# Per-job row weights for half-tile expert jobs, and the two-step scatter of a half tile's output

A Trainium2 kernel in raw Bass, reviewed for correctness before it was run.

## The reference

~~~python
import math
import jax, jax.numpy as jnp
from jax import lax
import numpy as np
D_MODEL = 1024
BATCH = 1
SEQ = 1024
DEPTH = 2
POOL_WINDOWS = (2, 4, 8, 16)
N_POOL_GROUPS = 4
POOL_GROUP = D_MODEL // N_POOL_GROUPS
HEAD_DIM = 64
N_HEADS = D_MODEL // HEAD_DIM
N_KV_HEADS = 4
GROUP_SIZE = N_HEADS // N_KV_HEADS
N_BRANCH = 3
CMP_LEN = 32
CMP_STRIDE = 16
CMP_HIDDEN = 4 * HEAD_DIM
SLC_LEN = 64
N_SEL = 4
WINDOW = 256
Q_BLOCK = 128
FORCED_SCORE = 1.0e4
N_BUCKETS = 32
MAX_DISTANCE = 128
D_FF = (7 * D_MODEL) // 2
N_EXPERTS = 8
TOP_K = 2
EPS = 1e-6
NEG = -1e30
TINY = 1e-30
kernel_name = "yoco_pool_nsa_moe_hybrid"
def rmsnorm(x, g):
    xf = x.astype(jnp.float32)
    y = xf * lax.rsqrt(jnp.mean(xf * xf, axis=-1, keepdims=True) + EPS)
    return (y * g.astype(jnp.float32)).astype(x.dtype)
def masked_softmax(s, mask):
    s = jnp.where(mask, s, NEG)
    m = jnp.max(s, axis=-1, keepdims=True)
    p = jnp.where(mask, jnp.exp(s - m), 0.0)
    return p / jnp.maximum(jnp.sum(p, axis=-1, keepdims=True), TINY)
def rel_bucket(dist):
    n = jnp.maximum(dist, 0)
    max_exact = N_BUCKETS // 2
    nf = jnp.maximum(n, 1).astype(jnp.float32)
    large = max_exact + (jnp.log(nf / max_exact) / math.log(MAX_DISTANCE / max_exact)
                         * (N_BUCKETS - max_exact)).astype(jnp.int32)
    large = jnp.minimum(large, N_BUCKETS - 1)
    return jnp.where(n < max_exact, n, large)
def pool_mixer(h, w_grp, scale):
    B, S, D = h.shape
    hg = h.reshape(B, S, N_POOL_GROUPS, POOL_GROUP)
    csum = jnp.cumsum(hg.astype(jnp.float32), axis=1)
    t = jnp.arange(S)
    pooled = []
    for gi, w in enumerate(POOL_WINDOWS):
        c = csum[:, :, gi]
        prev = jnp.pad(c, ((0, 0), (w, 0), (0, 0)))[:, :S]
        cnt = jnp.minimum(t + 1, w).astype(jnp.float32)[None, :, None]
        pooled.append((c - prev) / cnt)
    pooled = jnp.stack(pooled, axis=2)
    diff = (pooled - hg.astype(jnp.float32)).astype(h.dtype)
    y = jnp.einsum('bsgc,gcd->bsgd', diff, w_grp).reshape(B, S, D)
    return y * scale
def swiglu(h, wg, wu, wd):
    return (jax.nn.silu(h @ wg) * (h @ wu)) @ wd
def moe(h, router, wg, wu, wd):
    B, S, D = h.shape
    xf = h.reshape(-1, D)
    logits = jnp.einsum('nd,de->ne', xf, router, preferred_element_type=jnp.float32)
    top_val, top_idx = lax.top_k(logits, TOP_K)
    gate = jax.nn.softmax(top_val, axis=-1)
    flat_e = top_idx.reshape(-1)
    order = jnp.argsort(flat_e)
    tok = order // TOP_K
    sizes = jnp.bincount(flat_e, length=N_EXPERTS).astype(jnp.int32)
    xs = xf[tok]
    hid = jax.nn.silu(lax.ragged_dot(xs, wg, sizes)) * lax.ragged_dot(xs, wu, sizes)
    ys = lax.ragged_dot(hid, wd, sizes) * gate.reshape(-1)[order][:, None].astype(h.dtype)
    return jnp.zeros_like(xf).at[tok].add(ys).reshape(B, S, D)
def build_shared_kv(x, norm_kv, w_kv, g_k, cmp_pos, cmp_w1, cmp_w2):
    B, S, _ = x.shape
    y = rmsnorm(x, norm_kv)
    kv = (y @ w_kv).reshape(B, S, 2 * N_BRANCH, N_KV_HEADS, HEAD_DIM)
    k_c, v_c, k_s, v_s, k_w, v_w = [kv[:, :, i] for i in range(2 * N_BRANCH)]
    nc = (S - CMP_LEN) // CMP_STRIDE + 1
    idx = np.arange(nc)[:, None] * CMP_STRIDE + np.arange(CMP_LEN)[None, :]
    def compress(z, pos, w1, w2):
        blocks = z[:, idx] + pos[None, None, :, None, :]
        blocks = blocks.transpose(0, 1, 3, 2, 4).reshape(B, nc, N_KV_HEADS, CMP_LEN * HEAD_DIM)
        return jax.nn.silu(blocks @ w1) @ w2
    k_cmp = rmsnorm(compress(k_c, cmp_pos[0], cmp_w1[0], cmp_w2[0]), g_k[0])
    v_cmp = compress(v_c, cmp_pos[1], cmp_w1[1], cmp_w2[1])
    nsb = S // SLC_LEN
    def to_blocks(z):
        return (z.reshape(B, nsb, SLC_LEN, N_KV_HEADS, HEAD_DIM)
                 .transpose(0, 3, 1, 2, 4).reshape(B, N_KV_HEADS, nsb, SLC_LEN * HEAD_DIM))
    k_slc = to_blocks(rmsnorm(k_s, g_k[1]))
    v_slc = to_blocks(v_s)
    pad = ((0, 0), (WINDOW, 0), (0, 0), (0, 0))
    k_win = jnp.pad(rmsnorm(k_w, g_k[2]), pad)
    v_win = jnp.pad(v_w, pad)
    return (k_cmp, v_cmp, k_slc, v_slc, k_win, v_win)
def nsa_mixer(h, w_qg, g_q, w_o, rel_bias, k_cmp, v_cmp, k_slc, v_slc, k_win, v_win):
    B, S, _ = h.shape
    HD = N_HEADS * HEAD_DIM
    G, R, DH = N_KV_HEADS, GROUP_SIZE, HEAD_DIM
    qg = h @ w_qg
    q = rmsnorm(qg[..., :HD].reshape(B, S, G, R, DH), g_q) * (DH ** -0.5)
    gates = jax.nn.sigmoid(qg[..., HD:].astype(jnp.float32)).reshape(B, S, G, R, N_BRANCH).astype(h.dtype)
    nc = k_cmp.shape[1]
    nsb = S // SLC_LEN
    n_sel = min(N_SEL, nsb)
    cmp_start = np.arange(nc) * CMP_STRIDE
    cmp_end = jnp.asarray(cmp_start + CMP_LEN - 1, dtype=jnp.int32)
    slc_start = np.arange(nsb) * SLC_LEN
    overlap = np.clip(np.minimum(cmp_start[:, None] + CMP_LEN, slc_start[None, :] + SLC_LEN)
                      - np.maximum(cmp_start[:, None], slc_start[None, :]), 0, None) / CMP_LEN
    cmp_to_slc = jnp.asarray(overlap, dtype=jnp.float32)
    bias_tab = rel_bias.astype(jnp.float32).reshape(N_BUCKETS, G, R)
    bias_tab_g = bias_tab.transpose(1, 0, 2)
    g_idx = jnp.arange(G)
    jb = jnp.arange(nsb)
    def block(qb):
        t0 = qb * Q_BLOCK
        tq = t0 + jnp.arange(Q_BLOCK)
        qblk = lax.dynamic_slice_in_dim(q, t0, Q_BLOCK, axis=1)
        gblk = lax.dynamic_slice_in_dim(gates, t0, Q_BLOCK, axis=1)
        dc = tq[:, None] - cmp_end[None, :]
        s = jnp.einsum('bqgrd,bcgd->bgrqc', qblk, k_cmp, preferred_element_type=jnp.float32)
        s = s + bias_tab[rel_bucket(dc)].transpose(2, 3, 0, 1)
        p_cmp = masked_softmax(s, dc >= 0)
        o_cmp = jnp.einsum('bgrqc,bcgd->bqgrd', p_cmp.astype(v_cmp.dtype), v_cmp)
        imp = jnp.einsum('bgrqc,cj->bqgj', p_cmp, cmp_to_slc)
        blk_q = tq // SLC_LEN
        valid = jb[None, :] <= blk_q[:, None]
        forced = (jb[None, :] == 0) | (jb[None, :] == blk_q[:, None]) | (jb[None, :] == blk_q[:, None] - 1)
        score = jnp.where(forced[None, :, None, :], FORCED_SCORE,
                          jnp.where(valid[None, :, None, :], imp, NEG))
        _, sel = lax.top_k(score, n_sel)
        sel_t = sel.transpose(0, 2, 1, 3)
        flat = sel_t.reshape(B, G, Q_BLOCK * n_sel)[..., None]
        ks = jnp.take_along_axis(k_slc, flat, axis=2).reshape(B, G, Q_BLOCK, n_sel, SLC_LEN, DH)
        vs = jnp.take_along_axis(v_slc, flat, axis=2).reshape(B, G, Q_BLOCK, n_sel, SLC_LEN, DH)
        pos = sel_t[..., None] * SLC_LEN + jnp.arange(SLC_LEN)
        ds = tq[None, None, :, None, None] - pos
        bias_s = bias_tab_g[g_idx[None, :, None, None, None], rel_bucket(ds)]
        s = jnp.einsum('bqgrd,bgqnld->bgrqnl', qblk, ks, preferred_element_type=jnp.float32)
        s = (s + bias_s.transpose(0, 1, 5, 2, 3, 4)).reshape(B, G, R, Q_BLOCK, n_sel * SLC_LEN)
        mask_s = (ds >= 0).reshape(B, G, 1, Q_BLOCK, n_sel * SLC_LEN)
        p = masked_softmax(s, mask_s).reshape(B, G, R, Q_BLOCK, n_sel, SLC_LEN)
        o_slc = jnp.einsum('bgrqnl,bgqnld->bqgrd', p.astype(vs.dtype), vs)
        kw = lax.dynamic_slice_in_dim(k_win, t0, Q_BLOCK + WINDOW, axis=1)
        vw = lax.dynamic_slice_in_dim(v_win, t0, Q_BLOCK + WINDOW, axis=1)
        kpos = t0 - WINDOW + jnp.arange(Q_BLOCK + WINDOW)
        dw = tq[:, None] - kpos[None, :]
        mw = (dw >= 0) & (dw < WINDOW) & (kpos[None, :] >= 0)
        s = jnp.einsum('bqgrd,bkgd->bgrqk', qblk, kw, preferred_element_type=jnp.float32)
        s = s + bias_tab[rel_bucket(dw)].transpose(2, 3, 0, 1)
        p = masked_softmax(s, mw)
        o_win = jnp.einsum('bgrqk,bkgd->bqgrd', p.astype(vw.dtype), vw)
        return gblk[..., 0:1] * o_cmp + gblk[..., 1:2] * o_slc + gblk[..., 2:3] * o_win
    out = lax.map(block, jnp.arange(S // Q_BLOCK))
    out = out.transpose(1, 0, 2, 3, 4, 5).reshape(B, S, HD)
    return out @ w_o
def setup_inputs(seed: int = 0) -> dict:
    key = jax.random.key(seed)
    ks = iter(jax.random.split(key, 32))
    f32 = jnp.float32
    def nrm(shape, fan_in):
        return jax.random.normal(next(ks), shape, f32) * (fan_in ** -0.5)
    def gain(shape):
        return 1.0 + 0.05 * jax.random.normal(next(ks), shape, f32)
    n_a = DEPTH // 2
    n_b = DEPTH - n_a
    n_dense = (DEPTH + 1) // 2
    n_moe = DEPTH // 2
    HD = N_HEADS * HEAD_DIM
    return {
        "x": jax.random.normal(next(ks), (BATCH, SEQ, D_MODEL), f32),
        "rel_bias": 0.5 * jax.random.normal(next(ks), (N_BUCKETS, N_HEADS), f32),
        "norm_mix": gain((DEPTH, D_MODEL)),
        "norm_ffn": gain((DEPTH, D_MODEL)),
        "pool_w": nrm((n_a, N_POOL_GROUPS, POOL_GROUP, POOL_GROUP), POOL_GROUP),
        "pool_scale": gain((n_a, D_MODEL)),
        "norm_kv": gain((D_MODEL,)),
        "w_kv": nrm((D_MODEL, 2 * N_BRANCH * N_KV_HEADS * HEAD_DIM), D_MODEL),
        "g_k": gain((N_BRANCH, HEAD_DIM)),
        "cmp_pos": 0.1 * jax.random.normal(next(ks), (2, CMP_LEN, HEAD_DIM), f32),
        "cmp_w1": nrm((2, CMP_LEN * HEAD_DIM, CMP_HIDDEN), CMP_LEN * HEAD_DIM),
        "cmp_w2": nrm((2, CMP_HIDDEN, HEAD_DIM), CMP_HIDDEN),
        "w_qg": nrm((n_b, D_MODEL, HD + N_BRANCH * N_HEADS), D_MODEL),
        "g_q": gain((n_b, HEAD_DIM)),
        "w_o": nrm((n_b, HD, D_MODEL), HD),
        "ffn_wg": nrm((n_dense, D_MODEL, D_FF), D_MODEL),
        "ffn_wu": nrm((n_dense, D_MODEL, D_FF), D_MODEL),
        "ffn_wd": nrm((n_dense, D_FF, D_MODEL), D_FF),
        "router": nrm((n_moe, D_MODEL, N_EXPERTS), D_MODEL),
        "moe_wg": nrm((n_moe, N_EXPERTS, D_MODEL, D_FF), D_MODEL),
        "moe_wu": nrm((n_moe, N_EXPERTS, D_MODEL, D_FF), D_MODEL),
        "moe_wd": nrm((n_moe, N_EXPERTS, D_FF, D_MODEL), D_FF),
    }
def reference(x, rel_bias, norm_mix, norm_ffn, pool_w, pool_scale, norm_kv, w_kv, g_k,
              cmp_pos, cmp_w1, cmp_w2, w_qg, g_q, w_o, ffn_wg, ffn_wu, ffn_wd,
              router, moe_wg, moe_wu, moe_wd):
    n_a = DEPTH // 2
    shared = None
    for layer in range(DEPTH):
        h = rmsnorm(x, norm_mix[layer])
        if layer < n_a:
            x = x + pool_mixer(h, pool_w[layer], pool_scale[layer])
        else:
            j = layer - n_a
            x = x + nsa_mixer(h, w_qg[j], g_q[j], w_o[j], rel_bias, *shared)
        h = rmsnorm(x, norm_ffn[layer])
        i = layer // 2
        if layer % 2 == 0:
            x = x + swiglu(h, ffn_wg[i], ffn_wu[i], ffn_wd[i])
        else:
            x = x + moe(h, router[i], moe_wg[i], moe_wu[i], moe_wd[i])
        if layer == n_a - 1:
            shared = build_shared_kv(x, norm_kv, w_kv, g_k, cmp_pos, cmp_w1, cmp_w2)
    return x
_drawn_inputs = setup_inputs
def setup_inputs(seed=0):
    import zlib
    import numpy as np
    out = dict(_drawn_inputs(seed))
    spreads = {}
    factors = {'norm_kv': 2.702, 'g_k': 4.384, 'g_q': 4.023}
    for name, (base, spread) in spreads.items():
        noise = np.random.default_rng([zlib.crc32(name.encode()), seed]).standard_normal(out[name].shape)
        drawn = base * np.exp(spread * noise) if base else spread * noise
        out[name] = __import__('jax').numpy.asarray(drawn.astype(out[name].dtype))
    for name, factor in factors.items():
        out[name] = (out[name] * factor).astype(out[name].dtype)
    return out
~~~

## The kernel before

This version failed with a data race:

~~~text
RaceCondition: Single-core race (core 0)
WRITE(job_weights) without proper synchronization with prior op WRITE(job_weights) which is DVE instruction #2983, but this WRITE is only synchronized with DVE instructions through #2982.
Prior Instruction I-24609 : DVE TensorCopy out=[dt.float32@job_weights_set:[[3, 128], [1, 3]]] in=[dt.float32@slot_weights_set:R[DVE_tmp_24612][[67, 128], [1, 3]]] 
Current Instruction I-24614 : DVE TensorCopy out=[dt.float32@job_weights_set+2:[[3, 128], [1, 1]]] in=[dt.float32@twice_weights_set:R[DVE_tmp_24619][[67, 128], [1, 1]]]  update:S[moe_row_weights]++1
~~~

Parts that the change does not touch are left out, as marked.

~~~python
import concourse.bass as bass
from concourse import mybir
from contextlib import ExitStack, contextmanager
F32, F32R, I32, U32 = mybir.dt.float32, mybir.dt.float32r, mybir.dt.int32, mybir.dt.uint32
ALU, ACT, AX = mybir.AluOpType, mybir.ActivationFunctionType, mybir.AxisListType
SEQ, TILES, EPS = 1024, 8, 1e-6
N_GRP, GRP = 4, 256
N_EXP = 8
N_HEADS, N_KV, DH = 16, 4, 64
N_BUCKETS = 32
NEG, LOWEST = -1e30, -3.0e38
NEAR, CB = 384, 120
VEC = NEAR + 16 * 128
MAX_JOBS, JOB_COUNT_AT, WIDTH_ENDS_AT, WIDTH_COUNTS_AT = 13, 56, 56, 63
JOB_WIDTHS, LONGEST, RECORD_WORDS = (128, 192, 224, 256, 320, 352, 384), 3, 70
JOB_SHAPES = ((1, 0), (1, 1), (2, 0), (2, 1), (3, 0))
ROUTE_AT, ROUTE_CONSTS = {}, 0
for _name, _len in (("down", N_EXP), ("base", N_EXP), ("record", MAX_JOBS + 1), ("index", LONGEST * N_EXP), ("skip", LONGEST * N_EXP),
                    ("limit", len(JOB_WIDTHS) * LONGEST * N_EXP), ("code", LONGEST * N_EXP), ("place", 128)):
    ROUTE_AT[_name] = (ROUTE_CONSTS, _len)
    ROUTE_CONSTS += _len
@contextmanager
def phase_semaphores(nc):
    taken = []
    def new(name):
        taken.append(nc.alloc_semaphore(name))
# ... lines 27 to 30 left out
P = 128
D = 1024
KT = D // P
FF = 3584
MT = FF // P
GROUP = 2
NG = MT // GROUP
SLOT_TILES = N_EXP * TILES
E_REC = 4
SEGMENTS = 7
# ... lines 41 to 43 left out
def swiglu_jobs(nc, name, wgu, wd, jobs, n_jobs, gather, put, stores, last_base, ident, widths, row_weights, double, s_doubled):
    CAP = -(-max(widths) // P)
    with ExitStack() as ctx:
        new_semaphore = ctx.enter_context(phase_semaphores(nc))
        def sb(n, shape, dt=F32):
            return ctx.enter_context(nc.sbuf_tensor(f"{name}_{n}", shape, dt))
        def sem(n):
            return new_semaphore(f"{name}_{n}")
        stage, gu_raw = sb("stage", [P, CAP, D]), [sb(f"gu_raw{r}", [P, 2 * D]) for r in range(4)]
        s_gu_loaded = [sem(f"gu_loaded{r}") for r in range(4)]
        RING = len(gu_raw)
# ... lines 55 to 69 left out
        ps = [ctx.enter_context(nc.psum_tensor(f"{name}_ps{b}", [P, 512], F32)) for b in range(8)]
# ... lines 71 to 79 left out
        s_ids, s_rows, s_hid_zeroed = sem("ids_loaded"), sem("rows_loaded"), sem("hid_zeroed")
        s_hid_tr, s_row_weights, s_last_seen = sem("hid_turned"), sem("row_weights"), sem("last_seen")
        s_tr, s_tr_hi, s_tr_lo = sem("tr_done"), sem("tr_hi_done"), sem("tr_lo_done")
        block = ctx.enter_context(nc.Block())
        def job_count(eng):
            return eng.value_load(n_jobs, min_val=2, max_val=MAX_JOBS)
        def field(eng, j, f, lo, hi):
            return eng.value_load(jobs[0:1, bass.ds(j * E_REC + f, 1)], min_val=lo, max_val=hi)
        def each_job(eng, body):
            with eng.Fori(0, job_count(eng)) as j:
# ... lines 90 to 116 left out
        def _(sp):
            def source(j):
                return field(sp, j, 0, 0, wd.shape[0] // FF - 1)
            def load_gate_up(ws, j, n, r, first=False):
                if not first:
                    sp.wait_ge(s_gu_lo, j * MT + n + (3 - RING))
                tile = n if not isinstance(n, int) or n < MT else n - MT
                sp.dma_start(gu_raw[r][:, :], wgu[bass.ds((ws * MT + tile) * P, P), :]).then_inc(s_gu_loaded[r], 16)
            def load_down(ws, j, q, b):
                sp.wait_ge(s_wd_lo, j * NG + q + 1)
                src = wd[bass.ds((ws * NG + q) * GROUP * P, GROUP * P), :]
                sp.dma_start(wd_raw[b][:, :, :], src.rearrange("(a p) d -> p a d", p=P)).then_inc(s_wd_loaded[b], 16)
            first = source(0)
# ... lines 130 to 133 left out
            IN_JOB = NG - RING // 2
# ... lines 135 to 150 left out
            for r in range(2, RING):
                sp.wait_ge(s_gu_loaded[r], gu_load_count(ended, r, r))
                sp.sem_inc(s_ring_done, 1)
        @block.gpsimd
        def _(pool):
# ... lines 156 to 159 left out
            def fetch(j):
                base = field(pool, j, 1, 0, last_base)
                gather(pool, j, base, stage, ids, s_ids, s_rows)
            fetch(0)
            double(pool)
            clear()
            def store_job(j):
                pool.memset(yacc[:, :, :], 0.0).then_inc(s_zeroed, 1)
                pool.wait_ge(s_tr, j * KT + KT)
                fetch(j + 1)
                base = field(pool, j, 1, 0, last_base)
                def tile_done(t, tiles):
                    unit = 12 // tiles
                    pool.wait_ge(s_yadded, j * 24 * NG + (24 * NG + unit * (2 * t + 2)))
                    pool.sem_inc(s_store_seen, 1)
                put(pool, j, base, yacc, s_stored, per_height, tile_done)
                pool.wait_ge(s_stored, j * (16 * stores) + 16 * stores)
                pool.sem_inc(s_store_seen, 1)
            each_job(pool, store_job)
        @block.scalar
        def _(act):
# ... lines 181 to 192 left out
            def one_job(j, W):
                def job(W):
# ... lines 195 to 209 left out
                    def wdhi(q, b):
                        Q = j * NG + q
# ... lines 212 to 243 left out
        def _(dve):
            dve.sem_inc(s_hid, 2)
            dve.sem_inc(s_yadded, 24)
            dve.sem_inc(s_gu_lo, 2)
            dve.sem_inc(s_wd_lo, 2)
            dve.sem_inc(s_hlo, 2)
            def tr_lo(j1):
                for k in range(KT):
                    dve.wait_ge(s_tr_hi, j1 * KT + (k + 1))
                    dve.tensor_tensor(ht_lo[:, k, :], ps[k % 4][:, 0:CAP * P], ht_hi[:, k, :], ALU.subtract).then_inc(s_tr_lo, 1)
            def split(j, n, s, r):
                dve.wait_ge(s_gu_hi, j * MT + n + 1)
                dve.tensor_tensor(gu_lo[s][:, :, :, :].rearrange("p a k c -> p (a k c)"), gu_raw[r][:, :],
                                  gu_hi[s][:, :, :, :].rearrange("p a k c -> p (a k c)"), ALU.subtract).then_inc(s_gu_lo, 1)
            split(0, 0, 0, 0)
            tr_lo(0)
            split(0, 1, 1, 1)
            dve.wait_ge(s_hid_zeroed, 4)
            def one_job(j, W):
                def job(W):
                    whole, half_tile = job_shape(W)
                    tiles = whole + half_tile
                    unit = 12 // tiles
                    def product(N, s):
                        dve.wait_ge(s_silu, N + 1)
                        dve.wait_ge(s_gu, N + 3)
                        dve.tensor_tensor(hid[s][:, 0:W], act_gate[s][:, 0:W],
                                          gate_ps[s][:, W:2 * W] if W == P else up_ps[s][:, 0:W], ALU.mult).then_inc(s_hid, 1)
                    def hidlo(N, s, b):
                        dve.wait_ge(s_hhi, N + 1)
                        if half_tile:
                            at = whole * P
                            dve.tensor_tensor(hid_lo[b][:, s, 0:at], hid[s][:, 0:at], hid_hi[b][:, s, 0:at], ALU.subtract)
                            dve.tensor_tensor(hid_hi[b][:, s, at + P // 2:W + P // 2], hid[s][:, at:W], hid_hi[b][:, s, at:W],
                                              ALU.subtract).then_inc(s_hlo, 1)
                            return
                        dve.tensor_tensor(hid_lo[b][:, s, 0:W], up_ps[s][:, 0:W] if W == P else hid[s][:, 0:W],
                                          hid_hi[b][:, s, 0:W], ALU.subtract).then_inc(s_hlo, 1)
                    def wdlo(q, b):
                        dve.wait_ge(s_wd_hi, j * NG + q + 1)
                        dve.tensor_tensor(wd_lo[b][:, :, :], wd_raw[b][:, :, :], wd_hi[b][:, :, :], ALU.subtract).then_inc(s_wd_lo, 1)
                    def add_y(q):
                        dve.wait_ge(s_zeroed, j + 1)
                        for u in range(2 * tiles):
                            t, h = u // 2, u % 2
                            dve.wait_ge(s_yready, (j * NG + q) * 24 + (48 + unit * (u + 1)))
                            dve.wait_ge(s_yadded, (j * NG + q) * 24 + unit * (u + 1))
                            part = yacc[:, t, h * 512:(h + 1) * 512]
                            dve.scalar_tensor_tensor(out=part, in0=y_ps[u % 4][:, :], scalar=row_weights[1][:, t:t + 1], in1=part,
                                                     op0=ALU.mult, op1=ALU.add).then_inc(s_yadded, unit)
                    def post_and_split(m, s, b, r, first=False):
                        product(j * MT + m, s)
                        if W == P and not first:
                            hidlo(j * MT + (m - 1), 1 - s, b if s else 1 - b)
                        split(j, m + 2, s, r % RING)
                        if W > P:
                            hidlo(j * MT + m, s, b)
                    base = field(dve, j, 1, 0, last_base)
                    dve.wait_ge(s_yadded, j * 24 * NG + 24)
                    dve.sem_inc(s_last_seen, 1)
                    if half_tile:
                        dve.wait_ge(s_doubled, 32)
                        dve.tensor_copy(row_weights[1][:, :], row_weights[0][:, bass.ds(base, LONGEST)])
                        dve.tensor_copy(row_weights[1][:, whole:whole + 1], row_weights[2][:, bass.ds(base + whole, 1)]).then_inc(s_row_weights, 1)
                    else:
                        dve.tensor_copy(row_weights[1][:, :], row_weights[0][:, bass.ds(base, LONGEST)]).then_inc(s_row_weights, 1)
                    post_and_split(0, 0, 0, 2, first=True)
                    wdlo(0, 0)
                    dve.wait_ge(s_row_weights, j + 1)
                    post_and_split(1, 1, 0, 3)
                    with dve.Fori(0, NG // 2 - 1) as it:
                        m = it * 4
                        post_and_split(m + 2, 0, 1, 0)
                        wdlo(it * 2 + 1, 1)
                        add_y(it * 2)
                        post_and_split(m + 3, 1, 1, 1)
                        post_and_split(m + 4, 0, 0, 2)
                        wdlo(it * 2 + 2, 0)
                        add_y(it * 2 + 1)
                        post_and_split(m + 5, 1, 0, 3)
                    post_and_split(MT - 2, 0, 1, 0)
                    wdlo(NG - 1, 1)
                    post_and_split(MT - 1, 1, 1, 1)
                    if W == P:
                        hidlo(j * MT + (MT - 1), 1, 1)
                    add_y(NG - 2)
                    tr_lo(j + 1)
                    add_y(NG - 1)
                job(W)
            each_width(dve, one_job)
        @block.tensor
        def _(pe):
            pe.sem_inc(s_gu, 2)
            pe.sem_inc(s_yready, 48)
            def transpose_rows(j1):
                pe.wait_ge(s_rows, j1 * 16 * CAP + 16 * CAP)
                for k in range(KT):
                    if k >= 4:
                        pe.wait_ge(s_tr_lo, j1 * KT + (k - 3))
                    for t in range(CAP):
                        last = pe.transpose(ps[k % 4][:, t * P:(t + 1) * P], stage[:, t, k * P:(k + 1) * P], ident)
                    last.then_inc(s_tr, 1)
            transpose_rows(0)
            def one_job(j, W):
                def job(W):
                    whole, half_tile = job_shape(W)
                    tiles = whole + half_tile
                    unit = 12 // tiles
                    def gate_up(n, s):
                        N = j * MT + n
                        pe.wait_ge(s_hid, N + 1)
                        if W == P:
                            pe.wait_ge(s_gu_hi, N + 1)
                            rows_by_weights(n, s)
                            return
                        pe.wait_ge(s_gu_lo, N + 3)
                        for half, (out, done) in enumerate(((gate_ps[s], s_gate), (up_ps[s], s_gu))):
                            for k in range(KT):
                                pe.matmul(out[:, 0:W], gu_hi[s][:, half, k, :], ht_hi[:, k, 0:W], start=(k == 0), stop=False)
                                pe.matmul(out[:, 0:W], gu_hi[s][:, half, k, :], ht_lo[:, k, 0:W], start=False, stop=False)
                                last = pe.matmul(out[:, 0:W], gu_lo[s][:, half, k, :], ht_hi[:, k, 0:W],
# ... lines 365 to 377 left out
                    def turn_hidden(n, s):
                        N = j * MT + n
# ... lines 380 to 386 left out
                    def down(q, b):
                        Q = j * NG + q
                        pe.wait_ge(s_hlo, Q * 2 + 4)
                        pe.wait_ge(s_wd_lo, Q + 3)
                        for u in range(2 * tiles):
# ... lines 392 to 395 left out
                            cols = slice(h * 512, (h + 1) * 512)
                            if t == whole:
                                high = slice(t * P, t * P + P // 2)
                                pe.matmul(out, hid_hi[b][:, 0, rows], wd_hi[b][:, 0, cols], start=True, stop=False)
# ... lines 400 to 424 left out
                    else:
                        pe.sem_inc(s_hid_tr, MT)
                    pe.wait_ge(s_hid, j * MT + MT + 2)
                    transpose_rows(j + 1)
# ... lines 429 to 431 left out
class Chain:
    def __init__(self, eng, sem, base):
        self.eng, self.sem, self.base, self.n = eng, sem, base, 0
    def step(self, instruction):
        self.n += 1
        instruction.then_inc(self.sem, 1)
        self.eng.wait_ge(self.sem, self.base + self.n)
def row_rstd(pool, chain, rstd, sums, width, minus_half):
    chain.step(pool.tensor_scalar(rstd, sums, 1.0 / width, EPS, ALU.mult, ALU.add))
# ... lines 441 to 453 left out
def pool_mixer(nc, x, gain_mix, gain_ffn, pool_scale, pool_w, bands, x_mid, h_rows, h_parts, identity, ident,
               k_gains, k_gain_dram, rel_bias, onehot, vec_dram, ffn_wgu, gu_raw, s_gu_loaded):
    NB1, NK = N_BUCKETS + 1, (2 * N_KV + 1) * DH
    with ExitStack() as ctx:
        new_semaphore = ctx.enter_context(phase_semaphores(nc))
        def sb(n, shape, dt=F32):
            return ctx.enter_context(nc.sbuf_tensor(f"pool_{n}", shape, dt))
        def sem(n):
            return new_semaphore(f"pool_{n}")
# ... lines 463 to 474 left out
        d_ps = [ctx.enter_context(nc.psum_tensor(f"pool_d{s}", [P, KT, P], F32)) for s in range(2)]
        y_ps = [ctx.enter_context(nc.psum_tensor(f"pool_y{s}", [P, D], F32)) for s in range(2)]
# ... lines 477 to 520 left out
        def _(pool):
            pool.memset(minus_half[:, :], -0.5).then_inc(s_half, 1)
            pool.wait_ge(s_half, 1)
            def rstd(n, rs, ss, i, sums_made, done):
                pool.wait_ge(sums_made, i + 1)
                pool.sem_inc(s_seen, 1)
                row_rstd(pool, Chain(pool, s_pool, n), rs[:, i:i + 1], ss[:, i:i + 1], D, minus_half[:, :]).then_inc(done, 1)
            for i in range(3):
# ... lines 529 to 647 left out
def dense_ffn(nc, h_rows, h_parts, gu_raw, s_gu_loaded, wgu, wd, hid_parts, wd_parts, x_mid, x1, ident, next_loads, x_parts, row_sums, row_scales,
              normed, s_x1_out):
    W = 512
    HK = KT // 2
    PAIRS = MT // 2
    ORDER = (1, 6, 5, 7, 2, 4, 3)
    SUM_NO = {5: 1, 6: 2, 7: 3, 3: 4}
    DOWN = (1, 2, 6, 5, 7, 3, 4)
    HID_PART = {1: 0, 2: 1, 4: 2, 5: 3, 6: 4, 7: 5, 3: 6}
    CHUNKS = 7 * SEGMENTS
    with ExitStack() as ctx:
        new_semaphore = ctx.enter_context(phase_semaphores(nc))
        def sb(stack, n, shape, dt=F32):
            return stack.enter_context(nc.sbuf_tensor(f"ffn_{n}", shape, dt))
        def sem(n):
            return new_semaphore(f"ffn_{n}")
# ... lines 664 to 688 left out
        ADDED = ((y_11, 0, 0, 0), (y_22, 1, 4, 1), (y_12, 0, 0, 1), (y_sum, 1, 4, 0))
        minus_half = sb(ctx, "minus_half", [P, 4])
        ps = [ctx.enter_context(nc.psum_tensor(f"ffn_ps{b}", [P, W], F32)) for b in range(8)]
# ... lines 692 to 1136 left out
def project_heads(nc, h_rows, xt_lo, w_kvq, w_gate, k_gain, ident, qkv, kt_dram, qt_dram, gates, raw, w_lo1,
                  side_loads, late_loads, first_sum, gains, ss, rs, normed, s_raw_first, s_gain, s_x1_out):
    C, NC = 512, 5
    HK = KT // 2
    NG3 = 3 * N_HEADS
    STEPS, HEAD_STEPS = NC * TILES, range(TILES, NC * TILES)
    with ExitStack() as ctx:
        new_semaphore = ctx.enter_context(phase_semaphores(nc))
        def sb(n, shape, dt=F32):
            return ctx.enter_context(nc.sbuf_tensor(f"kvq_{n}", shape, dt))
        def sem(n):
            return new_semaphore(f"kvq_{n}")
# ... lines 1149 to 1164 left out
        acc = [ctx.enter_context(nc.psum_tensor(f"kvq_acc{b}", [P, C], F32)) for b in range(4)]
        t_ps = [ctx.enter_context(nc.psum_tensor(f"kvq_t{s}", [P, KT, P], F32)) for s in range(2)]
# ... lines 1167 to 1231 left out
        def _(pool):
            pool.memset(minus_half[:, :], -0.5).then_inc(s_half, 1)
            pool.wait_ge(s_half, 1)
            def row_scale(i):
                pool.wait_ge(s_sq, i - 3)
                pool.sem_inc(s_seen, 1)
                row_rstd(pool, Chain(pool, s_pool, i - 4), rs[:, i:i + 1], ss[:, i:i + 1], D, minus_half[:, 0:1]).then_inc(s_rs, 1)
            def store(n):
# ... lines 1240 to 1245 left out
            def head_scale(n):
                m, k = n - TILES, head_count(n)
                pool.wait_ge(s_hsum, m + 1)
                pool.sem_inc(s_seen, 1)
                row_rstd(pool, Chain(pool, s_pool, TILES // 2 + m), hs[m % 2][:, 0:k], hs[m % 2][:, 0:k], DH,
                         minus_half[:, 0:k]).then_inc(s_hrs, 1)
# ... lines 1252 to 1343 left out
        def _(dve):
# ... lines 1345 to 1363 left out
            def copy_raw(n):
# ... lines 1365 to 1368 left out
                dve.wait_ge(s_out_made, n + 1)
                dve.sem_inc(s_free, 1)
            def copy_values(n):
                dve.wait_ge(s_hsq, n - TILES + 1)
                dve.wait_ge(s_ot[n % 2], 16 * (n // 2))
                dve.tensor_copy(ot[n % 2][:, 0:C // 2], acc[n % 4][:, C // 2:C]).then_inc(s_out_made, 1)
            def scale_heads(n):
# ... lines 1376 to 1381 left out
                dve.wait_ge(s_scaled, m + 1)
                dve.sem_inc(s_free, 1)
                if n < 3 * TILES:
                    dve.tensor_tensor(nrm_heads(s, heads), nrm_heads(s, heads), kg[:, n // TILES - 1:n // TILES, :].to_broadcast([P, heads, DH]), ALU.mult).then_inc(s_norm, 1)
                else:
                    dve.sem_inc(s_norm, 1)
            def sum_heads(n):
                m, heads = n - TILES, head_count(n)
# ... lines 1390 to 1512 left out
def compress_keys(nc, zrow, first_w1, pos, w1, w2, kc_gain, ident, kct, vc, gates, load_q):
    NBL = 64
    with ExitStack() as ctx:
        new_semaphore = ctx.enter_context(phase_semaphores(nc))
        def sb(n, shape, dt=F32):
            return ctx.enter_context(nc.sbuf_tensor(f"cmp_{n}", shape, dt))
        def sem(n):
            return new_semaphore(f"cmp_{n}")
        MP = SEQ // 2
# ... lines 1522 to 1534 left out
        t_ps = [ctx.enter_context(nc.psum_tensor(f"cmp_t{s}", [P, MP], F32)) for s in range(4)]
        h_ps = [ctx.enter_context(nc.psum_tensor(f"cmp_h{s}", [P, N_KV, NBL], F32)) for s in range(2)]
        o_ps = [ctx.enter_context(nc.psum_tensor(f"cmp_o{s}", [NBL, N_KV, DH], F32)) for s in range(2)]
# ... lines 1538 to 1545 left out
        K_OUT, K_NORM, K_TURN = 1, 4, 12
# ... lines 1547 to 1630 left out
        def _(pe):
# ... lines 1632 to 1649 left out
            for z in range(2):
                for l in range(16):
# ... lines 1652 to 1661 left out
                    elif z == 0:
                        pe.wait_ge(s_h, 2)
                        pe.sem_inc(s_h_step, 1)
                    if z == 1 and l == K_OUT:
                        outputs(0)
# ... lines 1667 to 1681 left out
def attend(nc, qkv, kt_dram, qt, load_q, s_q, ot, s_ot_out, kt, kct, vc, gates, win, cmpb, sel_const, row_valid, ident, ot_dram, first_sum, shared,
           p_slc, first_out_weights):
    with ExitStack() as ctx:
        new_semaphore = ctx.enter_context(phase_semaphores(nc))
        def sb(n, shape, dt=F32):
            return ctx.enter_context(nc.sbuf_tensor(f"att_{n}", shape, dt))
        def sem(n):
            return new_semaphore(f"att_{n}")
        R = N_HEADS // N_KV
        NBL, NSB = 64, 16
# ... lines 1692 to 1705 left out
        s_ps = [ctx.enter_context(nc.psum_tensor(f"att_s{s}", [P, SEQ], F32)) for s in range(2)]
        t_ps = [ctx.enter_context(nc.psum_tensor(f"att_t{s}", [P, R, P], F32)) for s in range(2)]
        o_ps = [ctx.enter_context(nc.psum_tensor(f"att_o{s}", [P, 512], F32)) for s in range(2)]
# ... lines 1709 to 1717 left out
        CMP_AT, MIN_AT, LESS_AT, EXP_AT, SUM_AT, SHARE_AT, GROUP_AT, BLOCK_AT, TOP_AT, PICK_AT = (4, 6, 8, 10), 12, 14, 15, 17, 19, 21, 23, 25, 27
# ... lines 1719 to 2085 left out
def project_out(nc, ot_rows, w_o, x1, gain, router_gain, router, ident, x2_rows, h_rows, consts, before, token_ids, jobs, slot_ids, slot_to,
                slot_weights, shared, s_wo_first, s_ot_out):
    C, HK = 512, KT // 2
    E3 = LONGEST * N_EXP
    NR, NW = MAX_JOBS + 1, len(JOB_WIDTHS)
    with ExitStack() as ctx:
        new_semaphore = ctx.enter_context(phase_semaphores(nc))
        def sb(n, shape, dt=F32):
            return ctx.enter_context(nc.sbuf_tensor(f"out_{n}", shape, dt))
        def sem(n):
            return new_semaphore(f"out_{n}")
# ... lines 2097 to 2118 left out
        in_tile, tile_ids = sb("in_tile", [P, 2, 2, P], F32R), sb("tile_ids", [P, 2, 2, 3, SLOT_TILES], F32R)
        left, above = sb("left", [P, N_EXP, LONGEST]), sb("above", [P, NW, E3])
        level, height, code, key, order = (sb(n, [P, E3]) for n in ("level", "height", "code", "key", "order"))
        square, at = sb("square", [P, E3, E3]), sb("at", [P, NR, E3])
        record, record_i, ends = sb("record", [P, NR]), sb("record_i", [P, NR], I32), sb("ends", [P, 2 * NW])
        free = sb("free", [P, SLOT_TILES])
        acc = [ctx.enter_context(nc.psum_tensor(f"out_acc{s}", [P, D], F32)) for s in range(2)]
        t_ps = ctx.enter_context(nc.psum_tensor("out_t", [P, KT, P], F32))
        small = ctx.enter_context(nc.psum_tensor("out_small", [P, 3, N_EXP], F32))
        id_ps = ctx.enter_context(nc.psum_tensor("out_id", [P, 3, SLOT_TILES], F32))
# ... lines 2129 to 2185 left out
        def _(pool):
            pool.memset(minus_half[:, :], -0.5).then_inc(s_half, 1)
            pool.memset(ones[:, :], 1.0).then_inc(s_one, 1)
            pool.memset(jobs[:, :], 0).then_inc(s_spare, 1)
            pool.memset(slot_ids[:, SLOT_TILES:SLOT_TILES + LONGEST], 0).then_inc(s_spare, 1)
            pool.memset(slot_to[:, SLOT_TILES:SLOT_TILES + LONGEST], SEQ).then_inc(s_spare, 1)
            pool.memset(slot_weights[:, SLOT_TILES:SLOT_TILES + LONGEST], 0.0).then_inc(s_spare, 1)
            pool.wait_ge(s_half, 1)
            pool.wait_ge(s_spare, 4)
# ... lines 2195 to 2207 left out
            for i in range(TILES):
                pool.wait_ge(s_sq, i + 1)
                pool.sem_inc(s_seen, 1)
                row_rstd(pool, Chain(pool, s_rstd, i), rs[:, i:i + 1], ss[:, i:i + 1], D, minus_half[:, :]).then_inc(s_rs, 1)
                if i >= 1:
# ... lines 2213 to 2255 left out
        def _(dve):
# ... lines 2257 to 2300 left out
            def place_rows(i):
                dve.wait_ge(s_pos, i + 1)
                dve.tensor_tensor(place[:, :], pos_ps, const("base"), ALU.add).then_inc(s_taken, 1)
                dve.wait_ge(s_taken, i + 1)
                do(place_hot[:, :, :], chosen[:, i, :, :], mid(place[:, :], 2), ALU.mult)
# ... lines 2306 to 2351 left out
            flat = left[:, :, :].rearrange("p e c -> p (e c)")
            do(left[:, :, :], last(total_ps, LONGEST), const("skip").rearrange("p (e c) -> p e c", c=LONGEST), ALU.subtract)
            do(above[:, :, :], mid(flat, NW), const("limit").rearrange("p (n e) -> p n e", e=E3), ALU.is_gt)
            reduce(level[:, :], above[:, :, :].rearrange("p n e -> p e n"))
# ... lines 2356 to 2460 left out
def trunk(nc, x, onehot, rel_bias, gain_mix0, gain_ffn0, gain_ffn1, pool_w, pool_scale, chunk_gains, w_kvq, w_gate, k_gains,
          cmp_pos, cmp_w1, cmp_w2, w_o, ffn_wgu, ffn_wd, router_gain, router, moe_wgu, moe_wd, bands, identity, win_mask,
          sel_const, row_valid, route_const, before, token_ids, out):
    def dram(name, shape, dt=F32):
        return nc.dram_tensor(name, shape, dt, kind="Internal").ap()
# ... lines 2466 to 2473 left out
    with ExitStack() as whole:
        def sb(stack, name, shape, dt=F32):
            return stack.enter_context(nc.sbuf_tensor(name, shape, dt))
        ident_t = sb(whole, "ident", [P, P])
        ident = ident_t[:, :]
        k_gain_dram = dram("k_gain_dram", [1, (2 * N_KV + 1) * DH])
        ot, s_ot_out = [sb(whole, f"att_ot{s}", [P, 2, P]) for s in range(2)], [nc.alloc_semaphore(f"ot_out{s}") for s in range(2)]
        first_sum, shared = sb(whole, "first_sum", [P, 2 * D]), sb(whole, "shared", [P, 2 * D])
        s_gu_first = [nc.alloc_semaphore(f"gu_first{s}") for s in range(2)]
        s_raw_first, s_gain, s_wo_first = (nc.alloc_semaphore(n) for n in ("raw_first", "chunk_gain", "wo_first"))
        s_x1_out = [nc.alloc_semaphore(f"x1_out{n}") for n in range(4)]
        gu_raw = [first_sum[:, :], shared[:, :]]
        gains = sb(whole, "chunk_gains_sb", [P, 6, KT])
        row_sums, row_scales = (sb(whole, n, [P, TILES]) for n in ("row_sums", "row_scales"))
        fore = whole.enter_context(ExitStack())
        h_rows = sb(fore, "h_rows", [P, TILES, D])
        parts = fore.enter_context(ExitStack())
# ... lines 2491 to 2505 left out
        with ExitStack() as att:
# ... lines 2507 to 2514 left out
            s_q = [nc.alloc_semaphore(f"queries{s}") for s in range(2)]
# ... lines 2516 to 2521 left out
                first_w1 = [half.rearrange("p k n -> p (k n)").rearrange("p (l n) -> p l n", n=2 * P) for half in raw]
                def compress_inputs(sp, done):
                    for z in range(2):
                        rows = qkv[:, z * 256:(z + 1) * 256].rearrange("(m p l) (g d) -> p m g l d", p=P, l=2, d=DH)
                        for m in range(SEQ // 2 // P):
                            for l in range(2):
                                sp.dma_start(zrow[z][:, m, :, l, :], rows[:, m, :, l, :]).then_inc(done, 16)
                    for half in range(2):
                        sp.dma_start(first_w1[half], cmp_w1[0].rearrange("(l p) n -> p l n", p=P)[:, 8 * half:8 * half + 8, :]
                                     ).then_inc(done, 16)
                    return 18
                project_heads(nc, h_rows[:, :, :], xt_lo, w_kvq, w_gate, k_gain_dram[:, 0:2 * N_KV * DH], ident, qkv, kt_dram, qt_dram, gates, raw, w_lo1,
                              lambda sp, m, parts, done: bias_tables(sp, m, parts, bias_vec, win, win_mask, cmpb, done),
                              compress_inputs, first_sum, gains, row_sums, row_scales, normed, s_raw_first, s_gain, s_x1_out)
                compress_keys(nc, zrow, first_w1, cmp_pos, cmp_w1, cmp_w2, k_gain_dram[:, 2 * N_KV * DH:(2 * N_KV + 1) * DH],
                              ident, kct, vc, gates, load_q)
            kt = sb(att, "kt", [P, 2 * N_KV, 2, SEQ], F32R)
            attend(nc, qkv, kt_dram, qt, load_q, s_q, ot, s_ot_out, kt, kct, vc, gates, win, cmpb, sel_const, row_valid, ident, ot_dram, first_sum, shared,
                   p_slc, first_out_weights)
        jobs = sb(whole, "jobs", [1, RECORD_WORDS], I32)
        slot_ids, slot_to = (sb(whole, n, [P, SLOT_TILES + LONGEST], U32) for n in ("slot_ids", "slot_to"))
        slot_weights = sb(whole, "slot_weights", [P, SLOT_TILES + LONGEST])
        job_to, job_weights = sb(whole, "job_to", [P, LONGEST], U32), sb(whole, "job_weights", [P, LONGEST])
        twice_weights = sb(whole, "twice_weights", [P, SLOT_TILES + LONGEST])
        s_doubled = nc.alloc_semaphore("moe_doubled")
        project_out(nc, ot_dram, w_o, x1, gain_ffn1, router_gain, router, ident, out, h_moe, route_const, before, token_ids, jobs,
                    slot_ids, slot_to, slot_weights, shared, s_wo_first, s_ot_out)
        def expert_rows(pool, j, base, stage, ids, s_ids, s_rows):
            pool.tensor_copy(ids[:, :], slot_ids[:, bass.ds(base, LONGEST)]).then_inc(s_ids, 1)
            pool.wait_ge(s_ids, j + 1)
            pool.sem_inc(s_ids_seen, 1)
            for t in range(LONGEST):
                pool.indirect_dma_start(out=stage[:, t, :], out_offset=None, in_=h_moe,
                                        in_offset=bass.IndirectOffsetOnAxis(ap=ids[:, t:t + 1], axis=0)).then_inc(s_rows, 16)
        s_ids_seen = nc.alloc_semaphore("ids_seen")
        s_taken, s_put_seen = (nc.alloc_semaphore(f"moe_{n}") for n in ("taken", "put_seen"))
        spare = dram("spare", [LONGEST, LONGEST])
        low, high = slice(0, P // 2), slice(P // 2, P)
        def double(pool):
            for side in (low, high):
                pool.dma_start(twice_weights[side, :], slot_weights[low, :]).then_inc(s_doubled, 16)
        def add_to_output(pool, j, base, yacc, s_stored, per_height, tile_done):
            pool.tensor_copy(job_to[:, :], slot_to[:, bass.ds(base, LONGEST)]).then_inc(s_taken, 1)
            pool.wait_ge(s_taken, j + 1)
            pool.sem_inc(s_put_seen, 1)
            def add_tiles(shape):
                whole, half_tile = shape
                tiles = whole + half_tile
                for t in range(whole):
                    tile_done(t, tiles)
                    pool.indirect_dma_start(out=out, out_offset=bass.IndirectOffsetOnAxis(ap=job_to[:, t:t + 1], axis=0),
                                            in_=yacc[:, t, :], in_offset=None, bounds_check=SEQ - 1, oob_is_err=False,
                                            compute_op=ALU.add).then_inc(s_stored, 16)
                if half_tile:
                    tile_done(whole, tiles)
                    for n, side in enumerate((low, high)):
                        if n:
                            pool.wait_ge(s_stored, j * (16 * (LONGEST + 1)) + 16 * (whole + 1))
                        pool.indirect_dma_start(out=out, out_offset=bass.IndirectOffsetOnAxis(ap=job_to[low, whole:whole + 1], axis=0),
                                                in_=yacc[side, whole, :], in_offset=None, bounds_check=SEQ - 1, oob_is_err=False,
                                                compute_op=ALU.add).then_inc(s_stored, 16)
                for t in range(tiles + half_tile - 1, LONGEST):
                    pool.dma_start(spare[t:t + 1, :], ident_t[0:1, 0:LONGEST]).then_inc(s_stored, 16)
            per_height(pool, j, add_tiles)
        swiglu_jobs(nc, "moe", moe_wgu, moe_wd, jobs, jobs[0:1, JOB_COUNT_AT:JOB_COUNT_AT + 1], expert_rows, add_to_output, LONGEST + 1,
                    SLOT_TILES - 2, ident, JOB_WIDTHS, row_weights=(slot_weights, job_weights, twice_weights),
                    double=double, s_doubled=s_doubled)
_INS = ["x", "onehot", "rel_bias", "gain_mix0", "gain_ffn0", "gain_ffn1", "pool_w", "pool_scale", "chunk_gains", "w_kvq", "w_gate",
        "k_gains", "cmp_pos", "cmp_w1", "cmp_w2", "w_o", "ffn_wgu", "ffn_wd", "router_gain", "router", "moe_wgu", "moe_wd", "bands",
        "identity", "win_mask", "sel_const", "row_valid", "route_const", "before", "token_ids"]
def rel_bucket(dist):
    import math
    import numpy as np
    n = np.maximum(dist, 0)
    exact = N_BUCKETS // 2
    nf = np.maximum(n, 1).astype(np.float32)
    large = exact + (np.log(nf / np.float32(exact)) / np.float32(math.log(128 / exact)) * np.float32(N_BUCKETS - exact)).astype(np.int32)
    return np.where(n < exact, n, np.minimum(large, N_BUCKETS - 1))
def shape_constants():
    import numpy as np
    f = np.float32
    hot = np.zeros((N_BUCKETS + 1, VEC), f)
    def put(first, dist):
        last = N_BUCKETS - 1
        for c, (d, b) in enumerate(zip(dist, rel_bucket(dist))):
            if d < 0:
                hot[N_BUCKETS, first + c] = 1
            elif b != last:
                hot[b, first + c], hot[last, first + c] = -1, 1
    put(0, 255 - np.arange(3 * P - 1))
    for r in range(16):
        put(NEAR + r * P, r - 16 * (np.arange(P - 1) - 63) - 31)
    s, t = np.arange(P)[:, None], np.arange(P)[None, :]
    bands = np.zeros((P, 3, N_GRP, P), f)
    for g, w in enumerate((2, 4, 8, 16)):
        inside = (t - s >= 0) & (t - s < w)
        bands[:, 0, g] = inside / np.minimum(t + 1, w).astype(f) - (s == t)
        bands[:, 1, g] = inside / f(w) - (s == t)
        bands[:, 2, g] = (t + P - s < w) / f(w)
    nsb = SEQ // 64
    sel = np.zeros((P, 2 * TILES + 1, nsb), f)
    blk = np.arange(nsb)[None, :]
    for i in range(TILES):
        own = 2 * i + np.arange(P)[:, None] // 64
        sel[:, i] = np.where((blk >= 1) & (blk <= own - 2), 0, -8)
        sel[:, TILES + i] = (blk == 0) | (blk == own) | (blk == own - 1)
    sel[:, 2 * TILES] = nsb - np.arange(nsb)
    e3 = LONGEST * N_EXP
    route = {
        "down": N_EXP - np.arange(N_EXP), "base": SEQ * np.arange(N_EXP), "record": np.arange(MAX_JOBS + 1), "index": np.arange(e3),
        "skip": np.tile(JOB_WIDTHS[-1] * np.arange(LONGEST), N_EXP), "limit": np.repeat((0, *JOB_WIDTHS[:-1]), e3),
        "code": 4096 * np.repeat(np.arange(N_EXP), LONGEST)
        + 16 * (TILES * np.repeat(np.arange(N_EXP), LONGEST) + np.tile(JOB_WIDTHS[-1] // P * np.arange(LONGEST), N_EXP)),
        "place": np.arange(P),
    }
    rc = np.zeros((P, ROUTE_CONSTS), f)
    for name, (a, n) in ROUTE_AT.items():
# ... lines 2639 to 2644 left out
def kernel(x, rel_bias, norm_mix, norm_ffn, pool_w, pool_scale, norm_kv, w_kv, g_k, cmp_pos, cmp_w1, cmp_w2, w_qg, g_q,
# ... lines 2646 to 2676 left out
    for name in _INS:
        v = np.ascontiguousarray(arrays[name])
        ins[f"in_{name}"] = v
        args.append(nc.dram_tensor(f"in_{name}", v.shape, mybir.dt.from_np(v.dtype), kind="ExternalInput").ap())
    out = nc.dram_tensor("out_x", [SEQ, D], F32, kind="ExternalOutput").ap()
# ... lines 2682 to 2685 left out
~~~

## The change

A mixture-of-experts job whose width ends in a half tile takes the weights of its whole tiles from `slot_weights` and the weights of its last tile from `twice_weights`, where both partition halves hold the same 64 values. The change gives each of the two copies its own columns of `job_weights`, so that the two Vector writes are disjoint. On the GpSimd side, the wait between the scatter of the low half and that of the high half is followed by a `sem_inc`, as the other waits ahead of indirect DMAs are. Both edits keep the half-tile path ordered without a further wait on the Vector engine.

~~~diff
--- before.py
+++ after.py
@@ -302,9 +302,9 @@
                     dve.wait_ge(s_yadded, j * 24 * NG + 24)
                     dve.sem_inc(s_last_seen, 1)
                     if half_tile:
                         dve.wait_ge(s_doubled, 32)
-                        dve.tensor_copy(row_weights[1][:, :], row_weights[0][:, bass.ds(base, LONGEST)])
+                        dve.tensor_copy(row_weights[1][:, 0:whole], row_weights[0][:, bass.ds(base, whole)])
                         dve.tensor_copy(row_weights[1][:, whole:whole + 1], row_weights[2][:, bass.ds(base + whole, 1)]).then_inc(s_row_weights, 1)
                     else:
                         dve.tensor_copy(row_weights[1][:, :], row_weights[0][:, bass.ds(base, LONGEST)]).then_inc(s_row_weights, 1)
                     post_and_split(0, 0, 0, 2, first=True)
@@ -2576,8 +2576,9 @@
                     tile_done(whole, tiles)
                     for n, side in enumerate((low, high)):
                         if n:
                             pool.wait_ge(s_stored, j * (16 * (LONGEST + 1)) + 16 * (whole + 1))
+                            pool.sem_inc(s_put_seen, 1)
                         pool.indirect_dma_start(out=out, out_offset=bass.IndirectOffsetOnAxis(ap=job_to[low, whole:whole + 1], axis=0),
                                                 in_=yacc[side, whole, :], in_offset=None, bounds_check=SEQ - 1, oob_is_err=False,
                                                 compute_op=ALU.add).then_inc(s_stored, 16)
                 for t in range(tiles + half_tile - 1, LONGEST):
~~~

## The check

The check is the build for the chip, then a run in the instruction-level simulator with its race detector on. The run must end, and the outputs must be finite and agree with the reference within bounds. The ways it can end:

A. it passes
B. a data race: two accesses to the same memory (SBUF, PSUM or DRAM) that nothing orders, a PSUM bank conflict among them
C. a semaphore race: a wait that different increments can meet, or an increment or clear that is not ordered with a wait and can change what the wait sees
D. deadlock or hang: instructions wait on each other for ever, whether the build finds the cycle, the simulator stops, or the run times out
E. NaN or inf turns up in an output or on the way
F. wrong values: finite, but they differ from the reference by more than the check allows
G. a read of memory that was never written or still holds another tile's data, or an access out of bounds
H. the build refuses the kernel: no space, an operand or instruction that the hardware rules do not allow, or a check of the builder such as low-precision accumulation
I. the chip stops the program with an error

## The review, before the run

**The reported race.** The old first copy wrote columns 0 to 2 and the second rewrote column `whole`, with nothing between them. Now the first writes `row_weights[1][:, 0:whole]` and the second `whole:whole + 1`. The half-tile shapes in `JOB_SHAPES` are (1,1) and (2,1), so the pairs are {0},{1} and {0,1},{2}. They are disjoint, and `whole` is never 0.

**Columns no longer written.** For (1,1), column 2 keeps old or unwritten bytes. `add_y` is the only visible reader and uses `t = u // 2` with `u < 2 * tiles`, so it reads columns 0 and 1 only.

**Readers of the first copy.** It carries no increment; only the second does `then_inc(s_row_weights, 1)`. The detector speaks of being synchronized with DVE instructions "through #2982", so completion counts cumulatively along the engine. `dve.wait_ge(s_row_weights, j + 1)` therefore covers both copies. Each branch increments once per job, so the count is j + 1. The wait precedes the first `add_y`.

**Write after read across jobs.** Job j starts with `dve.wait_ge(s_yadded, j * 24 * NG + 24)`. The semaphore starts at 24 and gains 2·tiles·unit = 24 per group, with unit 12, 6 or 4. The wait thus needs every `add_y` of the previous job, so all old readers have finished.

**Source bounds.** `base` is at most 62 and the tables have 67 columns. `ds(base, whole)` ends by 64 and `ds(base + whole, 1)` by 65. `twice_weights` is filled by two DMAs of 16 each, and `dve.wait_ge(s_doubled, 32)` needs both.

**Scatter counts.** With `LONGEST` = 3, each shape must issue four DMAs:
- (1,0): 1 + 3 spare.
- (1,1): 1 + 2 + 1 spare.
- (2,0): 2 + 2 spare.
- (2,1): 2 + 2 + 0 spare.
- (3,0): 3 + 1 spare.

All give 64, matching `j * (16 * stores) + 16 * stores`. The middle wait asks for `j*64 + 16 * (whole + 1)`, exactly the sum of all DMAs issued so far in this job. No other increments can meet it, and it cannot hang.

**Low and high halves.** Both add into the same rows of `out` through `job_to[low, ...]`. The Trainium skill's page on DMA says an accumulating DMA loses updates if another access to the same bytes lands in between, and that only the completion semaphore orders two DMAs. The middle wait supplies that order. The added `pool.sem_inc(s_put_seen, 1)` raises a semaphore on which no visible line waits, so a different count per shape is harmless.

**`tile_done`.** After the last group's step 2t+1, `s_yadded` is `j*24*NG + 24*NG + unit*(2t+2)`, which is the awaited value.

**Rest of the half-tile path.** The old run stopped at the job's start, so the later half-tile lines may never have run under the detector.
- `hidlo` puts the residual in `hid_hi[b][:, s, at + 64:W + 64]`. For W = 320 that is 320 to 384, within three tiles, and it does not overlap the `at:W` it reads.
- One increment after two writes is enough by the cumulative rule. The PE waits `Q * 2 + 4`, which is 2 + 2(Q+1).
- Later Scalar writes of that region should be ordered through the PE's reads, but those lines are hidden.
- The first matmul of the half tile uses `start=True` on `out`. If `rows` spans 128 columns, all partitions of the bank are written before `add_y` reads them.

**Numerics.** Low partitions should hold high-part products and high partitions the residual times `wd_hi`. Both are scaled by the same weight from `twice_weights`, and the two scatters add them. The algebra is consistent.

**Least trusted place.** The hidden remainder of `down` for `t == whole`, together with the hidden Scalar waits that guard `hid_hi`, deserves the least trust. No visible line contradicts them.

Chances: A 68%, B 13%, C 5%, D 3%, E 1%, F 6%, G 2%, H 1%, I 1%.

Forecast: A

## The result

The version passed the check. It also gave the right result on a Trainium2 chip.

## Why

**The two Vector copies.** The earlier run failed because `row_weights[1][:, :]` wrote columns 0 to 2 and the next copy wrote `whole:whole + 1`. The report shows the second write at `job_weights_set+2`, so it came from the shape (2,1). It also shows that the detector does not take Vector program order as ordering two overlapping writes.

The new first copy writes `0:whole`. For (1,1) the two copies write {0} and {1}; for (2,1) they write {0, 1} and {2}. With no shared element there is nothing left to order between the two copies. Writing `0:tiles` would have brought the overlap back at column `whole`.

**The readers.** Only the second copy carries `.then_inc(s_row_weights, 1)`, and `dve.wait_ge(s_row_weights, j + 1)` stands before the first `add_y`. The report counts synchronization "through" an instruction number, so an increment on the later copy covers the earlier one; the pass agrees. With the increment on the first copy, this wait would no longer cover the second (not run); a longer path through other engines might still do so, since `down` waits on `s_hlo`, which Vector raises after both copies, and `add_y` waits on `s_yready`.

Column 2 is no longer written for (1,1). `add_y`, the one printed reader, does not read it either: `u` runs to `2 * tiles` = 4, so `t = u // 2` is 0 or 1.

**Reuse by the next job.** `dve.wait_ge(s_yadded, j * 24 * NG + 24)` waits for every earlier add. The semaphore starts at 24, and each group adds 2 · tiles · unit = 24 for unit 12, 6 or 4. With `NG` = 14, a job adds 336 whatever its shape.

**The source columns.** `base` is at most `SLOT_TILES - 2` = 62, so the reads end by column 65 of 67. `dve.wait_ge(s_doubled, 32)` needs both DMAs of `double`, 16 each.

**The two halves of the last tile.** Both scatters add into the rows named by `job_to[low, whole:whole + 1]`. The Trainium skill's page "DMA: Bandwidth & Descriptors" says that an accumulating DMA reads its destination and writes it later, and that a write landing in between is lost. It names the earlier DMA's semaphore as the order to use.

The wait asks for `16 * (whole + 1)` beyond the 64 · j of finished jobs. That is every DMA issued so far in this job: `whole` full tiles and the low half. No later DMA can fill the count in place of an earlier one. Asking for `16 * whole` would let the high half start while the low half is in flight (not run).

**The total per job.** The shapes (1,0), (1,1), (2,0), (2,1) and (3,0) issue 1+3, 1+2+1, 2+2, 2+2+0 and 3+1 DMAs. Each makes four, or 64 counts, as `16 * stores` requires. That final wait also protects `yacc` and `job_to` before the next job rewrites them.

**What is not settled.** No run has one edit without the other, so whether `pool.sem_inc(s_put_seen, 1)` was needed is open. It copies the habit of the other Pool waits ahead of indirect DMAs, and no printed line waits on `s_put_seen`. Nothing printed shows which job shapes the passing run met. The earlier report names only (2,1); a job of shape (1,1) may not have run.

## On a chip

A simulator pass covers one set of inputs. The skill pages on DMA and on VectorE describe stale reads and lost accumulates on silicon where no semaphore orders the accesses. Here a Trainium2 run also gave the right result, but nothing shown says which job shapes it met or how often it was repeated.

## The review in hindsight

The forecast of A was right. The deciding step was the set count under "The reported race": "the pairs are {0},{1} and {0,1},{2}. They are disjoint, and `whole` is never 0." The review then followed what the narrower copy gave up, the unwritten column 2, and closed it with `t = u // 2`.

Its reading of "through #2982" as cumulative completion settled the other doubt, that the first copy has no increment of its own. The shape-by-shape DMA count closed the middle wait.

One thing stayed thin. The `sem_inc` on `s_put_seen` was argued to be harmless from the printed lines, but the review did not ask why it was added. The runs do not answer that either. The remaining doubt was placed on lines that are left out, and the pass showed no fault there.

## What to carry to other kernels

When a race report names two writes of one engine, compare their element ranges: if the wider write need not cover the later one's elements, narrowing it to disjoint columns removes that overlap without a wait between the two writes. Then check every reader against the elements that are no longer written, for each shape. Where two accumulating DMAs hit the same rows, wait for the sum of all DMAs issued so far on that semaphore before issuing the second, and count that sum per shape.
